# A change to a kernel

A Trainium2 kernel in raw Bass. Each change is traced through the code before it is run; then its result is given, and at the end why.

## The inputs

From the reference program:

~~~python
D_MODEL = 1024
BATCH = 1
SEQ = 256
DEPTH = 1
DEC_BATCH = 1
DEC_SEQ = 1024
PAST_LEN = 256
GRID_W = 64
N_HEADS = 8
HEAD_DIM = 64
V_DIM = 2 * HEAD_DIM
ATTN_WIDTH = N_HEADS * V_DIM
D_HYENA = D_MODEL // 2
HYENA_ORDER = 2
FILTER_EMB = 33
FILTER_HIDDEN = 64
D_FF = 4 * D_MODEL
ROPE_THETA = 10000.0
EPS = 1e-6
Q_BLOCK = 128
DECAY_TARGET = 1e-2
FAST_DECAY_PCT = 0.3
SLOW_DECAY_PCT = 1.5
Q_COLS = N_HEADS * 2 * HEAD_DIM
K_COLS = N_HEADS * 2 * HEAD_DIM
V_COLS = N_HEADS * V_DIM
HY_COLS = 3 * D_HYENA
GATE_COLS = 2 * D_MODEL
IN_COLS = Q_COLS + K_COLS + V_COLS + HY_COLS + GATE_COLS
SPLITS = (Q_COLS, Q_COLS + K_COLS, Q_COLS + K_COLS + V_COLS, Q_COLS + K_COLS + V_COLS + HY_COLS)
kernel_name = "diff_hyena_prefix_dit_step"
~~~

The reference program's inputs, by name, type and shape:

~~~text
x_prompt: float32 [1, 256, 1024]
x_sample: float32 [1, 1024, 1024]
cache_k: float32 [1, 1, 256, 8, 2, 64]
cache_v: float32 [1, 1, 256, 8, 128]
c: float32 [1, 1024]
c_ctx: float32 [1024]
w_ada: float32 [1, 1024, 6144]
b_ada: float32 [1, 6144]
norm1_g: float32 [1, 1024]
norm2_g: float32 [1, 1024]
w_in: float32 [1, 1024, 6656]
lam_q1: float32 [1, 64]
lam_k1: float32 [1, 64]
lam_q2: float32 [1, 64]
lam_k2: float32 [1, 64]
attn_subln_g: float32 [1, 128]
conv_w: float32 [1, 3, 1536]
conv_b: float32 [1, 1536]
filt_w1: float32 [1, 33, 64]
filt_b1: float32 [1, 64]
filt_w2: float32 [1, 64, 64]
filt_b2: float32 [1, 64]
filt_w3: float32 [1, 64, 2048]
filt_freq: float32 [1, 64]
hy_bias: float32 [1, 2, 512]
w_br_attn: float32 [1, 1024, 1024]
w_br_hy: float32 [1, 512, 1024]
w_out: float32 [1, 1024, 1024]
w_up: float32 [1, 1024, 4096]
w_down: float32 [1, 4096, 1024]
final_g: float32 [1024]
~~~

## The kernel

This version passes the check below. Parts that the changes do not touch are left out, as marked.

~~~python
from contextlib import ExitStack, contextmanager
import math
import numpy as np
import concourse.bass as bass
from concourse import mybir
F32 = mybir.dt.float32
F32R = mybir.dt.float32r
ALU = mybir.AluOpType
ACT = mybir.ActivationFunctionType
AX = mybir.AxisListType
P = 128
D = 1024
KD = D // P
CTX, LAT, PAST = 256, 1024, 256
T = CTX + LAT
TT = T // P
SEGS = [(0, CTX), (CTX, LAT)]
CHUNKS = [(0, 256), (256, 512), (768, 512)]
NC = len(CHUNKS)
# ... lines 20 to 23 left out
FF = 4 * D
# ... lines 25 to 27 left out
Q_U, K_U, U_U, G_U = 8, 8, 12, 16
# ... lines 29 to 59 left out
def products(pe, out, w_hi, w_lo, x_hi, x_lo, first, last, loose=False):
# ... lines 61 to 64 left out
    at, m = CHUNKS[c]
# ... lines 66 to 76 left out
def stage_heads(nc, g, h_hi, h_lo, ahead_at, ahead_hi, ahead_lo):
# ... lines 78 to 85 left out
    with stage(nc, "hd") as st:
# ... lines 87 to 129 left out
        def _(sp):
            def load(j):
                if j >= AHEAD + 2:
                    sp.wait_ge(lo_done, j - 1 - AHEAD)
                src = g.d["w_proj"][j // 2 + j % 2 * Q_U] if j < N_QK else g.d["w_v"][j - N_QK]
                sp.dma_start(raw[j % 2][:], src).then_inc(raw_in[j % 2], 16)
# ... lines 136 to 153 left out
            for n in range(N_QK):
# ... lines 155 to 159 left out
                sp.wait_ge(evac, (n + 1) * NC)
# ... lines 161 to 197 left out
        def _(act):
            def weights(j):
                act.wait_ge(raw_in[j % 2], 16 * ((j - AHEAD) // 2 + 1))
                if QUARTERS <= j < N_QK + QUARTERS:
                    act.wait_ge(out_mm, NC * (j - QUARTERS + 1))
                elif j == N_QK + NB * QUARTERS - 1:
                    act.wait_ge(out_mm, QK_O + TT)
                elif j >= N_QK + QUARTERS:
                    act.wait_ge(quarter, j - N_QK - QUARTERS + 1)
                act.activation(w_hi[j % QUARTERS][:], raw[j % 2][:], ACT.Copy).then_inc(hi_done, 1)
# ... lines 208 to 217 left out
            for n in range(N_QK):
# ... lines 219 to 224 left out
                for c, (at, m) in enumerate(CHUNKS):
                    to = at + PAST if n % 2 and c else at
                    act.wait_ge(out_mm, n * NC + c + 1)
# ... lines 228 to 238 left out
        def _(pool):
            def weights(j):
                pool.wait_ge(hi_done, j + 1 - AHEAD)
                pool.tensor_tensor(w_lo[j % QUARTERS][:], raw[j % 2][:], w_hi[j % QUARTERS][:], ALU.subtract
                                   ).then_inc(lo_done, 1)
# ... lines 244 to 353 left out
def stage_attention(nc, g, h_hi, h_lo, w_hi, w_lo, l0_all, ss_all):
# ... lines 355 to 367 left out
    with stage(nc, "at") as st:
# ... lines 369 to 376 left out
        st.sb("first", [P, 4 * KD * P])
# ... lines 378 to 403 left out
        def _(sp):
            def load(j):
                if j >= AHEAD + 2:
                    sp.wait_ge(lo_done, j - 1 - AHEAD)
                sp.dma_start(raw[j % 2][:], g.d["w_proj"][N_QK + j]).then_inc(raw_in[j % 2], 16)
# ... lines 409 to 419 left out
            for u in range(STEPS):
# ... lines 421 to 424 left out
                if n is not None and n >= U_U:
                    sp.wait_ge(evac, NC * (n + 1))
# ... lines 427 to 450 left out
        def _(pool):
# ... lines 452 to 458 left out
            def weights(j):
                pool.wait_ge(hi_done, j + 1 - AHEAD)
                pool.tensor_tensor(w_lo[j % 2][:], raw[j % 2][:], w_hi[j % 2][:], ALU.subtract).then_inc(lo_done, 1)
# ... lines 462 to 471 left out
        def _(pe):
            def projection():
                for n in range(N):
                    if n >= AHEAD:
                        pe.wait_ge(lo_done, n + 1 - AHEAD)
                    for c, (at, m) in enumerate(THIRDS):
                        if n or c:
                            pe.wait_ge(evac, n * NC + c)
# ... lines 480 to 545 left out
        def _(act):
            def weights(j):
                act.wait_ge(raw_in[j % 2], 16 * ((j - AHEAD) // 2 + 1))
                if j >= 2:
                    act.wait_ge(out_mm, NC * (j - 1))
                act.activation(w_hi[j % 2][:], raw[j % 2][:], ACT.Copy).then_inc(hi_done, 1)
            def evacuate(x):
# ... lines 553 to 561 left out
                parts = [(0, m, 0 if n >= U_U else 2)] if c or n >= U_U else [(0, CTX, 1), (CTX, m - CTX, 2)]
# ... lines 563 to 566 left out
            def weigh_middle(n):
# ... lines 568 to 571 left out
                act.wait_ge(evac, NC * (n + 1))
# ... lines 573 to 678 left out
LAT_FT, CTX_FT = LAT // P, CTX // P
FTILES = LAT_FT + CTX_FT
HALF_T = [LAT // 2 // P, CTX // 2 // P]
# ... lines 682 to 697 left out
def filter_units():
    ctx = [(LAT_FT + j, c) for j in range(CTX_FT) for c in range(2)]
    low = [j for j in range(LAT_FT) if j % 2 == 0 and j < LAT_FT // 2 or LAT_FT // 2 <= j < 3 * LAT_FT // 4]
# ... lines 701 to 717 left out
def stage_head(nc, g, h_hi, h_lo, h_at):
# ... lines 719 to 722 left out
    RUN_AT = [x for x, (_, part) in enumerate(RUNS_OF) if part != "even"] + [R]
# ... lines 724 to 738 left out
    with stage(nc, "fd") as st:
        x_at = st.place()
        x_hi, x_lo = (st.sb(f"x{n}", [P, NL, CH], F32R) for n in ("hi", "lo"))
        xc_hi, xc_lo = (st.sb(f"xc{n}", [P, NX, CH], F32R) for n in ("hi", "lo"))
# ... lines 743 to 749 left out
        at = h_at
# ... lines 751 to 771 left out
        at = x_at + 4 * NL * CH
# ... lines 773 to 965 left out
        def _(pool):
# ... lines 967 to 974 left out
            def lower(i, low):
                src, x = SPLITS[i]
                pool.wait_ge(split_hi, i + 1)
                pool.tensor_tensor(lo_of(x), src, hi_of(x), ALU.subtract).then_inc(low, 1)
# ... lines 979 to 1016 left out
        def _(pe):
# ... lines 1018 to 1061 left out
            def unit(m):
# ... lines 1063 to 1075 left out
                parts = [ops] if RUN_AT[u + 1] - RUN_AT[u] == 1 else [ops[2:], ops[:2]]
# ... lines 1077 to 1151 left out
        def _(act):
# ... lines 1153 to 1173 left out
            def first_split(p):
                act.wait_ge(made, PAIR_ORDER.index((0, p)) + 1)
                for i in range(FIRST_AT[p], FIRST_AT[p + 1]):
                    upper(i)
            def square(k):
                act.wait_ge(*x_landed(k))
                act.activation(stream[k % STREAM][:], stream[k % STREAM][:], ACT.Square).then_inc(squared, 1)
# ... lines 1181 to 1188 left out
            def odd_split(p):
                act.wait_ge(made, PAIR_ORDER.index((1, p)) + 1)
# ... lines 1191 to 1193 left out
            def shift(k):
# ... lines 1195 to 1203 left out
                act.wait_ge(shifted, POOL_LOWS.index(k) + 1)
# ... lines 1205 to 1259 left out
            act.wait_ge(made, PAIR_ORDER.index((1, 0)) + 1)
# ... lines 1261 to 1476 left out
def stored_columns(mirror, tile):
    first, L, tile = (CTX, LAT, tile) if tile < HALF_T[0] else (0, CTX, tile - HALF_T[0])
    first += mirror * (L // 2)
    return slice(first + tile * P, first + (tile + 1) * P)
def folded_columns(mirror, tile):
    if not mirror:
        return stored_columns(mirror, tile)
    first, L, tile = (CTX, LAT, tile) if tile < HALF_T[0] else (0, CTX, tile - HALF_T[0])
# ... lines 1485 to 1504 left out
def stage_hyena(nc, g, z, v_at):
    JOBS = [(mirror, tile) for tile in range(HT) for mirror in range(2)]
    LAT_JOBS = 2 * HALF_T[0]
    with stage(nc, "hy") as st:
# ... lines 1509 to 1521 left out
        x1 = [st.over(f"x1{c}", spec_at + c * 4 * T, [P, T]) for c in range(2)] + [
# ... lines 1523 to 1540 left out
        def _(sp):
# ... lines 1542 to 1550 left out
            for c in range(2, CHT):
                sp.dma_start(x1[c][:], g.convT[CHT + c]).then_inc(x1_in, 16)
# ... lines 1553 to 1556 left out
            for c in range(2):
                sp.dma_start(x1[c][:], g.convT[CHT + c]).then_inc(x1_in, 16)
# ... lines 1559 to 1567 left out
        def _(pe):
# ... lines 1569 to 1600 left out
            def forward(o, j, c, tiles, last):
                hi, lo = (e_hi, e_lo) if even_tile(j) == (c == 0) else (o_hi, o_lo)
                unit, at = (2 * j + c, 0) if j < LAT_FT else (FWD_U - 1, 2 * (j - LAT_FT) + c - HALF_T[0])
                m = o * NU + unit
                first = 0 if j < LAT_FT else HALF_T[0]
# ... lines 1606 to 1614 left out
            for o in range(2):
# ... lines 1616 to 1634 left out
                for i in range(HT):
# ... lines 1636 to 1642 left out
                    for x, (q, half) in enumerate(PARTS):
                        hi, lo = (gs_hi, gs_lo) if half else (gc_hi, gc_lo)
# ... lines 1645 to 1818 left out
def stage_merge(nc, g, z, z_at, l0_all, ss_all, early_at, x2, o_first):
# ... lines 1820 to 1829 left out
    with stage(nc, "mg") as st:
# ... lines 1831 to 1833 left out
        st.sb("early", [P, CHT * T + ON_Z * UNITS * VD])
# ... lines 1835 to 1874 left out
        def _(sp):
# ... lines 1876 to 1892 left out
            for n in range(KD):
# ... lines 1894 to 1897 left out
                if n + 2 < KD:
                    sp.wait_ge(summed, NC * (n + 1))
                    load_gates(n + 2, s)
            sp.wait_ge(mm, NC * (KD - 1))
            sp.dma_start(next_raw[:], g.d["w_tail"][0]).then_inc(next_in, 16)
        @block.scalar
        def _(act):
            def weights(n):
                s = n % 2
                act.wait_ge(raw_in[s], 16 * (n // 2 + 1))
                if n >= 2:
                    act.wait_ge(mm, NC * (n - 1))
                act.activation(w_hi[s][:], raw[s][:], ACT.Copy).then_inc(hi_done, 1)
# ... lines 1911 to 1954 left out
        def _(pool):
            def weights(n):
                pool.wait_ge(hi_done, n + 1)
                pool.tensor_tensor(w_lo[n % 2][:], raw[n % 2][:], w_hi[n % 2][:], ALU.subtract).then_inc(lo_done, 1)
            weights(0)
            weights(1)
            for n in range(KD):
                for c, (at, m) in enumerate(CHUNKS):
                    pool.wait_ge(gated, n * NC + c + 1)
# ... lines 1964 to 1966 left out
                    elif c == 0 and n == KD - 1:
                        pool.wait_ge(summed, NC * n)
# ... lines 1969 to 1976 left out
            pool.wait_ge(summed, NC * KD)
        @block.tensor
        def _(pe):
# ... lines 1980 to 2024 left out
            for n in range(1, KD):
                pe.wait_ge(lo_done, n + 1)
                for c in range(NC):
                    pe.wait_ge(gated, (n - 1) * NC + c + 1)
# ... lines 2029 to 2032 left out
        def _(dve):
# ... lines 2034 to 2075 left out
            for n in range(KD):
                dve.wait_ge(sig, n + 1)
                for c, (at, m) in enumerate(CHUNKS):
                    dve.wait_ge(mm, n * NC + c + 1)
# ... lines 2080 to 2089 left out
PARTS_OF = [(0, 2), (1, 3)]
OUT_BANKS = 5
GEMM_BANKS = 4
W_SLOTS = 4
GT = 4
GROUPS = FF // P // GT
PAIRS_UP = FF // P // 2
HK = KD // 2
def out_jobs():
    jobs = [(n, n, c) for n in range(KD) for c in (0, 1)]
    jobs += [(KD + n, n, 2) for n in range(KD)]
    jobs += [(2 * KD + n, n, 3) for n in range(KD)]
    return jobs
def up_products():
    begun = [(0, i, g) for i in (1, 2) for g in range(2)]
    first = [(0, i, 0) for i in (5, 6, 3, 7, 4)]
    early = [(1, 1, 0), (1, 2, 0)]
    second = [(0, i, 1) for i in (5, 6, 3, 7, 4)]
# ... lines 2108 to 2114 stand in the diff
    for i in range(GROUPS):
        last = i == GROUPS - 1
        if last:
            jobs += [(GT * i + n // 2, n, c) for c in C_ORDER for n in range(KD)]
        else:
            jobs += [(GT * i + n // 2, n, c) for n in range(KD) for c in range(NC)]
    return jobs
def stage_tail(nc, g, from_at, m_row, rows_to, next_at, next_raw, next_hi, next_lo):
    OUTS, DOWNS = out_jobs(), down_jobs()
    UPS, EMPTIED = up_products()
    N_OUT = 3 * KD
    N_DOWN = GT * GROUPS
    LAST_OUT = {j: x for x, (j, _, _) in enumerate(OUTS)}
    LAST_DOWN = {j: x for x, (j, _, _) in enumerate(DOWNS)}
    FIRST_LAST = len(DOWNS) - NC * KD
    UP_AT = {job: x for x, job in enumerate(UPS)}
    COPIED = {job: n + 1 for n, job in enumerate(x for x in EMPTIED if x[1] in (1, 5, 6))}
    RECTIFIED = {job: n + 1 for n, job in enumerate(x for x in EMPTIED if x[1] == 4)}
    MIXED = {job: n + 1 for n, job in enumerate(x for x in EMPTIED if x[1] in (2, 3, 7))}
    GROUP_AT = {1: (0, 0), 2: (0, 1), 5: (1, 0), 6: (1, 1), 3: (2, 0), 7: (2, 1), 4: (3, 0)}
    M_LATE = [4, 5, 0, 1, 2, 3, 6, 7]
    SQ0, SQ1 = KD, 3 * KD
    with stage(nc, "tl") as st:
# ... lines 2138 to 2147 left out
        x1 = st.over("x1", x_at, [P, KD, T])
        xr = st.over("xr", x_at, [P, KD, T], F32R)
        block_at = [first_at, first_at + KD * 8 * QUADS[0][1], second_at, second_at + KD * 8 * QUADS[2][1]]
        m_hi, m_lo = ([st.over(f"m{x}{c}", block_at[c] + i * 4 * KD * QUADS[c][1], [P, KD, QUADS[c][1]], F32R)
                       for c in range(NQ)] for i, x in enumerate(("hi", "lo")))
        def factor(name, at, w):
            return [st.over(f"{name}{x}", at + i * 4 * HK * w, [P, HK, w], dt)[:]
                    for i, x, dt in ((0, "hi", F32R), (1, "lo", F32R), (1, "whole", F32))]
        f = {}
        t_at = base
        for p, (c, d) in enumerate(PARTS_OF):
            w = QUADS[c][1]
            size = 8 * HK * w
            f["b11", p], f["b21", p] = (factor(f"{n}{p}", block_at[c] + i * size, w) for i, n in enumerate(("b11", "b21")))
            f["b22", p], f["t1", p] = (factor(f"{n}{p}", block_at[d] + i * size, w) for i, n in enumerate(("b22", "t1")))
            f["t2", p], f["t3", p] = (factor(f"{n}{p}", t_at + i * size, w) for i, n in enumerate(("t2", "t3")))
            t_at += 2 * size
            f["t4", p] = [x[:, HK:KD, QUADS[q][0]:QUADS[q][0] + w] for x, q in ((xr, d), (xr, c), (x1, c))]
        FACTOR = {1: "b11", 2: "b21", 5: "t1", 6: "t2", 3: "b22", 7: "t3", 4: "t4"}
        late_at = base + 2 * 8 * HK * QUADS[0][1]
# ... lines 2168 to 2173 left out
        slot_at = [w_at + slot * (1 + s) for s in range(W_SLOTS)]
        w_hi, w_lo = ([st.over(f"w{x}{s}", slot_at[s] + i * 4 * KD * P, [P, KD, P], F32R) for s in range(W_SLOTS)]
                      for i, x in enumerate(("hi", "lo")))
        w_hi1, w_lo1 = (st.over(f"w{x}one", base + 25600 + i * 4 * KD * P, [P, KD, P], F32R)
                        for i, x in enumerate(("hi", "lo")))
        sums_w = st.over("sumsw", slot_at[0], [P, 4, HK, P])
        g_hi, g_lo = ([st.over(f"g{x}{s}", slot_at[s + 1] + i * 4 * KD * P, [P, 2, HK, P], F32R) for s in range(3)]
                      for i, x in enumerate(("hi", "lo")))
        g_hi.append(st.over("ghi3", g3_at, [P, 1, HK, P], F32R))
        g_lo.append(st.over("glo3", g3_at + 4 * HK * P, [P, 1, HK, P], F32R))
        tmp = x1[:, 0:2]
# ... lines 2185 to 2204 left out
        spread, xm_done, shifted, first_h, first_l, t_made, late_h, a_done = (st.sem(x) for x in (
            "spread", "xm_done", "shifted", "first_h", "first_l", "t_made", "late_h", "a_done"))
        x1_out = [st.sem(f"x1_out{s}") for s in range(3)]
        low = {n: st.sem(f"low_{n}") for n in ("b22", "t1", "t2", "t3", "t4")}
# ... lines 2209 to 2212 left out
        u_in = [[st.sem(f"u_in{s}{k}") for k in range(GT)] for s in range(2)]
# ... lines 2214 to 2216 left out
        def quad(c):
            at, m = QUADS[c]
            return slice(at, at + m)
# ... lines 2220 to 2226 left out
        def source(j):
            if j < N_OUT:
                return j % KD
            if j < N_OUT + 2 * PAIRS_UP:
                u = j - N_OUT
                return KD + 2 * GT * (u // GT) + u % GT
            u = j - N_OUT - 2 * PAIRS_UP
            return KD + 2 * GT * (u // GT) + GT + u % GT
        def landed(j):
            return raw_in[j % 2], 16 * (j // 2 + j % 2)
        def up_cols(job):
            _, i, p = job
            return quad(PARTS_OF[p][i in (3, 7)])
        def sum_cols(q):
            if q < SQ0:
                return q, slice(0, MID)
            return q % KD, quad(1 + q // KD)
        def adds_before_sum(q):
            if q < SQ0:
# ... lines 2246 to 2248 left out
        def _(sp):
            def load(j):
                if 3 <= j <= N_OUT + 1:
                    sp.wait_ge(lo_done, j - 2)
                elif N_OUT + 1 < j <= N_OUT + 2 * PAIRS_UP + 1:
                    q = (j - N_OUT) // 2 - 1
                    sp.wait_ge(sums_made, 4 * q + 4)
                    sp.wait_ge(gl_done, 4 * q + (4 if j % 2 else 1))
                elif j > N_OUT + 2 * PAIRS_UP + 1:
                    sp.wait_ge(lo_done, j - 2 - 2 * PAIRS_UP)
                sp.dma_start(raw[j % 2][:], g.d["w_tail"][source(j)]).then_inc(raw_in[j % 2], 16)
            def keep(n, cols, sem):
                sp.dma_start(g.x1[n, :, cols], x1[:, n, cols]).then_inc(sem, 16)
            def store_u(job):
# ... lines 2263 to 2267 left out
                cols = quad(p)
# ... lines 2269 to 2271 left out
            def load_u(group):
# ... lines 2273 to 2276 left out
                for k in range(GT):
                    u = GT * group + k
# ... lines 2279 to 2281 left out
            def load_rows(rows):
                for x in x1_out:
                    sp.wait_ge(x, 16 * KD)
                for k in rows:
                    sp.dma_start(x2[k][:], g.x1[k]).then_inc(row_in[k], 16)
            load(1)
            sp.dma_start(x1[:], g.d["xT"].rearrange("k p t -> p k t")).then_inc(x_in, 16)
            for j in range(2, 6):
                load(j)
            for n in range(KD):
                sp.wait_ge(added, 2 * n + 2)
                keep(n, slice(0, MID), x1_out[0])
                load(n + 6)
            for c in (2, 3):
                for n in range(KD):
                    sp.wait_ge(added, c * KD + n + 1)
                    keep(n, quad(c), x1_out[c - 1])
                    if (c - 1) * KD + n + 6 <= N_OUT + 1:
                        load((c - 1) * KD + n + 6)
# ... lines 2301 to 2308 stand in the diff
                    load(N_OUT + 2 * q + 2)
                elif (i, p) == (5, 0 if q else 1):
                    load(N_OUT + 2 * q + 3)
                if job == (PAIRS_UP - 1, 5, 0):
                    sp.wait_ge(up_mm, UP_AT[PAIRS_UP - 1, 2, 1] + 1)
                    load_u(0)
# ... lines 2315 to 2325 stand in the diff
                for k in range(KD):
                    sp.wait_ge(scaled, j * KD + k + 1)
                    sp.dma_start(g.y[k, :, columns(c)], x2[k][:, columns(c)]).then_inc(stored, 16)
            sp.wait_ge(stored, 16 * NC * KD)
        @block.scalar
        def _(act):
            def out_weights(j):
                if j >= N_OUT:
                    return
                act.wait_ge(*landed(j))
                if j == 2:
                    act.wait_ge(mm, LAST_OUT[0] + 1)
                elif j == 3:
                    act.wait_ge(m_l, 2 * KD + 2)
                elif j in (4, 5):
                    act.wait_ge(m_l, 2 * KD + 4)
                    if j == 5:
                        act.wait_ge(mm, LAST_OUT[0] + 1)
                elif j > 5:
                    act.wait_ge(mm, LAST_OUT[j - W_SLOTS] + 1)
                act.activation(weight_slot(j)[0][:], raw[j % 2][:], ACT.Copy).then_inc(hi_done, 1)
            def down_weights(j):
                if j >= N_DOWN:
                    return
                act.wait_ge(*landed(N_OUT + 2 * PAIRS_UP + j))
                if j == 0:
                    act.wait_ge(gl_done, 4 * PAIRS_UP - 1)
                elif j < W_SLOTS:
                    act.wait_ge(up_mm, UP_AT[PAIRS_UP - 1, (2, 6, 7)[j - 1], 1] + 1)
                else:
                    act.wait_ge(down_mm, LAST_DOWN[j - W_SLOTS] + 1)
                act.activation(w_hi[j % W_SLOTS][:], raw[j % 2][:], ACT.Copy).then_inc(hi_done, 1)
            def up_weights(q, i):
                if q >= PAIRS_UP:
                    return
                if q == 0 and i < 3:
                    act.wait_ge(mm, LAST_OUT[N_OUT - 3 + i] + 1)
                if i == 0:
                    act.wait_ge(*landed(N_OUT + 2 * q))
                    src = raw[0][:].rearrange("p (h k) c -> p h k c", h=2)
                elif i == 3:
                    act.wait_ge(*landed(N_OUT + 2 * q + 1))
                    src = raw[1][:, HK:].rearrange("p (h k) c -> p h k c", h=1)
                else:
                    act.wait_ge(sums_made, 4 * q + 2 * i)
                    src = sums_w[:, 2 * i - 2:2 * i]
                if q:
                    act.wait_ge(up_mm, UP_AT[q - 1, (2, 6, 7, 4)[i], 1] + 1)
                act.activation(g_hi[i][:], src, ACT.Copy).then_inc(gh_done, 1)
            def square(q):
                n, cols = sum_cols(q)
                act.wait_ge(added, adds_before_sum(q))
                if q == 0:
                    act.wait_ge(mm, LAST_OUT[1] + 1)
                if q >= 2:
                    act.wait_ge(summed, q - 1)
                act.activation(sq[q % 2][:, 0:cols.stop - cols.start], x1[:, n, cols], ACT.Square).then_inc(sq_done, 1)
# ... lines 2383 to 2386 left out
            def shift(c, k):
                act.wait_ge(xm_done, c * KD + k + 1)
                act.activation(x1[:, k, quad(c)], x1[:, k, quad(c)], ACT.Identity,
                               bias=g.mod[:, SHIFT2 + k, QUAD_SEG[c]:QUAD_SEG[c] + 1]).then_inc(shifted, 1)
            def first_upper(p, h):
                c = PARTS_OF[p][0]
                act.wait_ge(shifted, c * KD + HK * (h + 1))
                act.activation(f["b21" if h else "b11", p][0], x1[:, HK * h:HK * h + HK, quad(c)], ACT.Copy
                               ).then_inc(first_h, 1)
            def late_upper(name, p):
                d = PARTS_OF[p][1]
                hi, _, src = f[name, p]
                if name == "b22":
                    act.wait_ge(shifted, (d + 1) * KD)
                    src = x1[:, HK:KD, quad(d)]
                else:
                    act.wait_ge(t_made, 4 * p + ("t1", "t2", "t3", "t4").index(name) + 1)
                if name == "t4":
                    act.wait_ge(low["b22"], p + 1)
                act.activation(hi, src, ACT.Copy).then_inc(late_h, 1)
            def empty(job):
                q, i, p = job
                if i in (2, 3, 7):
                    return
                w = QUADS[PARTS_OF[p][0]][1]
                act.wait_ge(up_mm, UP_AT[job] + 1)
                src = up_bank[i][p][:, 0:w]
                if i == 4:
                    if q:
                        act.wait_ge(u_stored[1][p], 16 * q)
                    out = u_out[:, 1, up_cols(job)]
                    act.activation(out, src, ACT.Relu).then_inc(rectified, 1)
                    act.wait_ge(rectified, RECTIFIED[job])
                    act.activation(out, out, ACT.Square).then_inc(squared, 1)
                    return
                if i == 1 and q == 0:
                    act.wait_ge(t_made, 4 * p + 3)
                elif i == 6:
                    act.wait_ge(mixed, MIXED[q, 2, p])
                elif q:
                    act.wait_ge(mixed, MIXED[q - 1, 3 if i == 1 else 7, p])
                act.activation(tmp[:, int(i == 5), quad(p)], src, ACT.Copy).then_inc(copied, 1)
            def prepare(job):
                q, i, p = job
                if (i, p) == (5, 0):
                    up_weights(q + 1, 0)
                elif (i, p) == (6, 1):
                    up_weights(q + 1, 1)
                elif (i, p) == (4, 1):
                    up_weights(q + 1, 2)
                    up_weights(q + 1, 3)
            def split_u(group, part=None):
# ... lines 2439 to 2441 left out
                elif group >= 2:
                    act.wait_ge(down_mm, LAST_DOWN[GT * (group - 1) - 1] + 1)
                for k in range(GT) if part is None else part:
                    act.wait_ge(u_in[s][k], 16 * (group // 2 + 1))
                    act.activation(u_hi[s][:, k], u_raw[s][:, k], ACT.Copy).then_inc(u_h, 1)
            def final_square(y, n, cols):
# ... lines 2448 to 2450 left out
                elif y == 0:
                    act.wait_ge(u_l, 2 * GROUPS - 2)
                    act.wait_ge(u_l2, 2 * GROUPS - 2)
                act.activation(fsq[:, y % 2, cols], x2[n][:, cols], ACT.Square).then_inc(sq_done, 1)
            for k in range(KD):
                for c in (0, 1):
                    act.activation(m_hi[c][:, k], m_row[k][:, quad(c)], ACT.Copy).then_inc(m_h, 1)
                if k == 2:
                    out_weights(1)
            for i, k in enumerate(M_LATE):
                for c in (2, 3):
                    act.activation(m_hi[c][:, k], m_row[k][:, quad(c)], ACT.Copy).then_inc(m_h, 1)
                if i in (1, 3):
                    out_weights(2 + i // 2)
            for n in range(KD):
                out_weights(n + W_SLOTS)
                square(n)
            at = [slice(c.start // P, c.stop // P) for c in map(quad, range(NQ))]
            deviation(0, at[0])
            deviation(1, at[1])
            out_weights(KD + W_SLOTS)
            out_weights(KD + W_SLOTS + 1)
            for k in range(KD):
                shift(0, k)
            out_weights(KD + W_SLOTS + 2)
            for h in range(2):
                first_upper(0, h)
            for k in range(KD):
                shift(1, k)
# ... lines 2480 to 2493 stand in the diff
                    deviation(2, at[2])
                elif j >= 2:
                    for k in range(4 * j - 8, 4 * j - 4):
                        shift(2, k)
                square(2 * KD + j)
            late_upper("b22", 0)
            late_upper("t1", 0)
            square(2 * KD + 4)
            up_weights(0, 0)
            late_upper("t2", 0)
# ... lines 2504 to 2530 stand in the diff
                    down_weights(0)
                    down_weights(1)
                    split_u(0, (0, 1))
                elif job == (PAIRS_UP - 1, 6, 1):
                    split_u(0, (2, 3))
            down_weights(2)
            down_weights(3)
            split_u(1)
            for x, (j, n, c) in enumerate(DOWNS):
                if LAST_DOWN[j] == x:
                    down_weights(j + W_SLOTS)
                    if j % GT == GT - 1 and j // GT + 2 < GROUPS:
                        split_u(j // GT + 2)
# ... lines 2544 to 2549 left out
            deviation(NQ + NC - 1, tiles(C_ORDER[-1]))
        @block.gpsimd
        def _(pool):
            def weights(j):
                if j >= N_OUT + N_DOWN:
                    return
                pool.wait_ge(hi_done, j)
                hi, lo = weight_slot(j)
                s = j % 2
                pool.tensor_tensor(lo[:], raw[s][:], hi[:], ALU.subtract).then_inc(lo_done, 1)
            def up_weights(q, i):
                if q >= PAIRS_UP:
                    return
                pool.wait_ge(gh_done, 4 * q + i + 1)
                if i == 0:
                    src = raw[0][:].rearrange("p (h k) c -> p h k c", h=2)
                elif i == 3:
                    src = raw[1][:, HK:].rearrange("p (h k) c -> p h k c", h=1)
# ... lines 2568 to 2581 stand in the diff
                    pool.wait_ge(up_mm, UP_AT[PAIRS_UP - 1, 3, 1] + 1)
                elif group == 1:
                    for p in range(2):
                        for r in range(2):
                            pool.wait_ge(u_stored[r][p], 16 * PAIRS_UP)
                else:
                    pool.wait_ge(down_mm, LAST_DOWN[GT * (group - 1) - 1] + 1)
                for k in (1, 3):
                    pool.wait_ge(u_h, GT * group + k + 1)
# ... lines 2591 to 2615 stand in the diff
                weights(N_OUT + j)
                if j % GT == 3 and j // GT + 1 < GROUPS:
                    lower_u(j // GT + 1)
            pool.wait_ge(lo_done, N_OUT - 1 + N_DOWN)
        @block.tensor
        def _(pe):
            def out_free(x):
                if x >= OUT_BANKS:
                    pe.wait_ge(added, x - OUT_BANKS + 1)
            def out_part(x, k):
                j, n, c = OUTS[x]
                hi, lo = weight_slot(j)
                return products(pe, bank[x % OUT_BANKS][:, 0:QUADS[c][1]], hi[:, k], lo[:, k], m_hi[c][:, k],
# ... lines 2629 to 2644 left out
            def up(job):
                q, i, p = job
                w = QUADS[PARTS_OF[p][0]][1]
                s, at = GROUP_AT[i]
                pe.wait_ge(gl_done, 4 * q + s + 1)
                if q == 0:
                    if i in (1, 2):
                        pe.wait_ge(first_l, 2 * p + i)
                    else:
                        pe.wait_ge(low[FACTOR[i]], p + 1)
# ... lines 2655 to 2671 left out
                hi, lo, _ = f[FACTOR[i], p]
                for k in range(HK):
                    mm_ = products(pe, up_bank[i][p][:, 0:w], g_hi[s][:, at, k], g_lo[s][:, at, k], hi[:, k], lo[:, k],
                                  i in (1, 2, 5) and k == 0, i in (4, 2, 3) and k == HK - 1, True)
                mm_.then_inc(up_mm, 1)
            def down_free(x):
                if x >= GEMM_BANKS:
                    pe.wait_ge(f_added, x - GEMM_BANKS + 1)
                else:
                    pe.wait_ge(mixed, MIXED[PAIRS_UP - 1, 3 if x >= 2 else 2, 1])
            def down(x):
# ... lines 2683 to 2686 left out
                pe.wait_ge(lo_done, N_OUT + j)
# ... lines 2688 to 2737 left out
            token_sums(1, NQ + NC - 1, SQ1 + KD * NC, tiles(C_ORDER[-1]))
            spread_out(1, NQ + NC - 1, tiles(C_ORDER[-1]))
        @block.vector
        def _(dve):
            def out_add(x):
                _, n, c = OUTS[x]
                dve.wait_ge(mm, x + 1)
                s = QUAD_SEG[c]
                dve.scalar_tensor_tensor(out=x1[:, n, quad(c)], in0=bank[x % OUT_BANKS][:, 0:QUADS[c][1]],
                                         scalar=g.mod[:, GATE1 + n, s:s + 1], in1=x1[:, n, quad(c)],
                                         op0=ALU.mult, op1=ALU.add).then_inc(added, 1)
            def sum_up(q):
                _, cols = sum_cols(q)
                dve.wait_ge(sq_done, q + 1)
                src = sq[q % 2][:, 0:cols.stop - cols.start]
                if q in (0, KD, 2 * KD):
                    dve.tensor_copy(acc[:, cols], src).then_inc(summed, 1)
                else:
                    dve.wait_ge(summed, q)
                    dve.tensor_tensor(acc[:, cols], acc[:, cols], src, ALU.add).then_inc(summed, 1)
# ... lines 2758 to 2768 left out
            def modulate(c, k):
# ... lines 2770 to 2773 left out
                dve.scalar_tensor_tensor(out=x1[:, k, quad(c)], in0=x1[:, k, quad(c)], scalar=a[:, k, s:s + 1],
                                         in1=norm_bank[c][:, 0:m], op0=ALU.mult, op1=ALU.mult).then_inc(xm_done, 1)
            def tokens(name, p):
                c, d = PARTS_OF[p]
                top, bottom = x1[:, 0:HK], x1[:, HK:KD]
                t1, t2 = f["t1", p][2], f["t2", p][2]
                if name == "t1":
                    dve.wait_ge(shifted, d * KD + HK)
                    ins = dve.tensor_tensor(t1, top[:, :, quad(d)], top[:, :, quad(c)], ALU.subtract)
                elif name == "t3":
                    ins = dve.tensor_tensor(f["t3", p][2], bottom[:, :, quad(d)], top[:, :, quad(d)], ALU.subtract)
                elif name == "t2":
                    dve.wait_ge(shifted, d * KD + KD)
                    dve.wait_ge(t_made, 4 * p + 1)
                    ins = dve.tensor_tensor(t2, bottom[:, :, quad(d)], t1, ALU.subtract)
                else:
                    dve.wait_ge(t_made, 4 * p + 2)
                    dve.wait_ge(first_l, 2 * p + 2)
                    ins = dve.tensor_tensor(bottom[:, :, quad(c)], bottom[:, :, quad(c)], t2, ALU.subtract)
                ins.then_inc(t_made, 1)
            def first_lower(p, h):
# ... lines 2795 to 2803 stand in the diff
                    return
                for s in range(2):
                    dve.wait_ge(*landed(N_OUT + 2 * q + s))
                if q:
                    dve.wait_ge(gl_done, 4 * q - 1)
                else:
                    dve.wait_ge(mm, LAST_OUT[N_OUT - W_SLOTS] + 1)
                a11, a12 = raw[0][:, 0:HK], raw[0][:, HK:]
                a21, a22 = raw[1][:, 0:HK], raw[1][:, HK:]
                s1, s2, s4, s3 = (sums_w[:, i] for i in range(4))
                dve.tensor_tensor(s1, a21, a22, ALU.add).then_inc(sums_made, 1)
                dve.wait_ge(sums_made, 4 * q + 1)
                dve.tensor_tensor(s2, s1, a11, ALU.subtract).then_inc(sums_made, 1)
                dve.wait_ge(sums_made, 4 * q + 2)
                dve.tensor_tensor(s4, a12, s2, ALU.subtract).then_inc(sums_made, 1)
                dve.tensor_tensor(s3, a11, a21, ALU.subtract).then_inc(sums_made, 1)
            def empty(job):
                q, i, p = job
                if i in (1, 5, 6, 4):
                    return
                w = QUADS[PARTS_OF[p][0]][1]
                r = int(i == 7)
                out = u_out[:, r, up_cols(job)]
                dve.wait_ge(up_mm, UP_AT[job] + 1)
                dve.wait_ge(copied, COPIED[q, {2: 1, 3: 6, 7: 5}[i], p])
                if q and i in (2, 7):
                    dve.wait_ge(u_stored[r][p], 16 * q)
                dve.tensor_tensor(out, up_bank[i][p][:, 0:w], tmp[:, r, quad(p)], ALU.add).then_inc(mixed, 1)
                dve.wait_ge(mixed, MIXED[job])
                dve.scalar_tensor_tensor(out=out, in0=out, scalar=0.0, in1=out, op0=ALU.max, op1=ALU.mult
                                         ).then_inc(made, 1)
            def lower_u(group, part=(0, 2)):
                s = group % 2
                if group == 0:
                    dve.wait_ge(up_mm, UP_AT[PAIRS_UP - 1, 3, 1] + 1)
                elif group == 1:
                    for p in range(2):
                        for r in range(2):
                            dve.wait_ge(u_stored[r][p], 16 * PAIRS_UP)
                else:
                    dve.wait_ge(down_mm, LAST_DOWN[GT * (group - 1) - 1] + 1)
                for k in part:
                    dve.wait_ge(u_h, GT * group + k + 1)
                    dve.tensor_tensor(u_lo[s][:, k], u_raw[s][:, k], u_hi[s][:, k], ALU.subtract).then_inc(u_l2, 1)
            def down_add(x):
# ... lines 2849 to 2851 left out
                if x < NC * KD:
                    dve.wait_ge(row_in[n], 16)
                else:
                    dve.wait_ge(f_added, x - NC * KD + 1)
# ... lines 2856 to 2858 left out
            def final_sum(y, cols, first):
                dve.wait_ge(sq_done, SQ1 + y + 1)
                if first:
# ... lines 2862 to 2878 left out
            for k in range(KD):
                for c in (0, 1):
                    dve.wait_ge(m_h, 2 * k + c + 1)
                    dve.tensor_tensor(m_lo[c][:, k], m_row[k][:, quad(c)], m_hi[c][:, k], ALU.subtract).then_inc(m_l, 1)
            dve.wait_ge(a_done, 1)
            for i, k in enumerate(M_LATE):
                for c in (2, 3):
                    dve.wait_ge(m_h, 2 * KD + 2 * i + c - 1)
                    dve.tensor_tensor(m_lo[c][:, k], m_row[k][:, quad(c)], m_hi[c][:, k], ALU.subtract).then_inc(m_l, 1)
                if i == 4:
                    dve.wait_ge(x_in, 16)
                    out_add(0)
                    out_add(1)
            for n in range(1, KD):
                out_add(2 * n)
                out_add(2 * n + 1)
                sum_up(n - 1)
            sum_up(KD - 1)
            scale_of(0, quad_tiles(0))
            scale_of(1, quad_tiles(1))
            out_add(2 * KD)
            out_add(2 * KD + 1)
            for k in range(KD):
                modulate(0, k)
            out_add(2 * KD + 2)
            for k in range(KD):
                modulate(1, k)
            out_add(2 * KD + 3)
            for h in range(2):
                first_lower(0, h)
            sum_up(SQ0)
            out_add(2 * KD + 4)
# ... lines 2911 to 2921 stand in the diff
                out_add(3 * KD + n)
                sum_up(2 * KD + n - 1)
                for k in range(4 * n - 4, 4 * n):
                    modulate(2, k)
            out_add(3 * KD + 3)
            sum_up(2 * KD + 2)
            tokens("t1", 0)
            out_add(3 * KD + 4)
            sum_up(2 * KD + 3)
            tokens("t2", 0)
# ... lines 2932 to 2962 stand in the diff
                if job == (PAIRS_UP - 1, 2, 1):
                    lower_u(0, (0,))
                elif job == (PAIRS_UP - 1, 7, 1):
                    lower_u(0, (2,))
# ... lines 2967 to 2973 stand in the diff
                y = x - FIRST_LAST
                b, n = divmod(y, KD)
                down_add(x)
                if y:
                    before, k = divmod(y - 1, KD)
                    final_sum(y - 1, columns(C_ORDER[before]), k == 0)
                if b and n == 1:
                    scale_of(NQ + b - 1, tiles(C_ORDER[b - 1]))
                if b and 3 <= n < KD - 1:
                    for k in (2 * n - 6, 2 * n - 5):
                        finish(b - 1, k)
            final_sum(NC * KD - 1, columns(C_ORDER[-1]), False)
            scale_of(NQ + NC - 1, tiles(C_ORDER[-1]))
            for k in range(KD):
                finish(NC - 1, k)
def build(nc, d, scratch="Internal"):
# ... lines 2990 to 3002 left out
    g.u, g.x1 = dram("s_u", (FF // P, P, T)), dram("s_x1", (KD, P, T))
    g.y, g.new_k, g.new_v = d["y"], d["new_k"], d["new_v"]
    with stage(nc, "all") as st:
# ... lines 3006 to 3013 left out
        with stage(nc, "h") as hs:
            h_at = hs.place()
            h_hi = hs.sb("hi", [P, KD, T], F32R)
            h_lo = hs.sb("lo", [P, KD, T], F32R)
            ahead = stage_head(nc, g, h_hi, h_lo, h_at)
            first = stage_heads(nc, g, h_hi, h_lo, *ahead)
            v_at = stage_attention(nc, g, h_hi, h_lo, *first, l0_all, ss_all)
        with stage(nc, "z") as zs:
            z_at = zs.place()
            z = [zs.sb(n, [P, HT, CH]) for n in ("F", "M")]
            early = stage_hyena(nc, g, z, v_at)
            handed = stage_merge(nc, g, z, z_at, l0_all, ss_all, *early)
# ... lines 3026 to 3048 left out
def frequencies(L):
    if L == CTX:
        return np.concatenate([np.arange(0, L, 2), np.arange(1, L, 2)])
    low = [np.arange(at, L // 2, step) for at, step in ((0, 4), (2, 4), (1, 2))]
# ... lines 3053 to 3065 left out
def two_parts(a):
    a = np.ascontiguousarray(a, dtype=np.float32)
    hi = rounded(a)
# ... lines 3069 to 3181 left out
~~~

## The check

Each version is built for the chip and then run in the instruction-level simulator with its race detector on. The run must end, and the outputs must be finite and agree with the reference within bounds. A version can fail by a data race, a semaphore race, a deadlock, NaN or inf, wrong values, a read of memory that it has not written, or a refusal by the build. The simulator fills memory that was never written with NaN and refuses most reads of bytes that still belong to an earlier tile. The race detector takes semaphore waits and drains, with what follows from them, as order. Queue order serves between TensorE's matmuls and transposes, except in the row-tile case below; on another engine it does not order a compute instruction's write after an earlier compute instruction's read, whatever the distance. It also counts as data races, when nothing orders them, two engines on one PSUM bank and 32-partition quadrant, reads included; two matmuls from different row tiles of one tiling mode into one bank and quadrant; and two Pool instructions in which different Q7 cores both read or both write the same 16 partitions, the cores being counted from each operand's start partition. A wait on an engine's compute instruction covers its earlier compute instructions. Most reads of SBUF or PSUM bytes last written under another tensor's name are refused, padding included.

## Change 1, to the kernel above

~~~diff
--- before.py
+++ after.py
@@ -2108,7 +2108,8 @@
     rest = [(q, i, g) for q in range(1, PAIRS_UP) for i in (1, 2, 5, 6, 3, 7, 4) for g in range(2)]
     rest = [x for x in rest if x not in early]
     last = [(PAIRS_UP - 1, i, g) for i in (1, 2, 5, 3, 6, 7, 4) for g in range(2)]
-    parts = [(0, i, 0) for i in (1, 2, 5, 6, 3, 7, 4)] + early + [(0, i, 1) for i in (1, 2, 5, 6, 3, 7, 4)]
+    parts = [(0, i, 0) for i in (1, 2, 5, 6, 3, 7, 4)] + [(0, i, 1) for i in (1, 2)] + early
+    parts += [(0, i, 1) for i in (5, 6, 3, 7, 4)]
     return begun + first + early + second + rest[:-len(last)] + last, parts + rest
 def down_jobs():
     jobs = []
@@ -2301,8 +2302,10 @@
             for job in UPS:
                 q, i, p = job
                 if (q, i, p) == (PAIRS_UP - 1, 3, 0):
+                    load(N_OUT + 2 * PAIRS_UP + 2)
                     sp.wait_ge(up_mm, UP_AT[PAIRS_UP - 1, 3, 1] + 1)
                     load_rows(range(HK))
+                    load(N_OUT + 2 * PAIRS_UP + 3)
                 if i in (3, 4):
                     store_u(job)
                 if (i, p) == (2, 1):
@@ -2315,11 +2318,11 @@
                 elif job == (PAIRS_UP - 1, 7, 1):
                     sp.wait_ge(up_mm, UP_AT[PAIRS_UP - 1, 7, 1] + 1)
                     load_rows(range(HK, KD))
-                    load(N_OUT + 2 * PAIRS_UP + 2)
             first = N_OUT + 2 * PAIRS_UP
             load_u(1)
             for j in range(3, N_DOWN):
-                load(first + j)
+                if j > 3:
+                    load(first + j)
                 if j % GT == 3 and j // GT + 2 < GROUPS:
                     load_u(j // GT + 2)
             for j, c in enumerate(C_ORDER):
@@ -2480,14 +2483,13 @@
             out_weights(KD + W_SLOTS + 3)
             for h in range(2):
                 first_upper(1, h)
-            square(SQ0)
-            square(SQ0 + 1)
-            out_weights(2 * KD)
-            square(SQ0 + 2)
-            for n in range(3, KD):
+            for n in range(4):
                 square(SQ0 + n)
-                if n < 6:
-                    out_weights(2 * KD + n - 2)
+            for n in range(4, KD):
+                if n < KD - 1:
+                    out_weights(KD + W_SLOTS + n)
+                square(SQ0 + n)
+            out_weights(KD + W_SLOTS + KD - 1)
             for j in range(4):
                 out_weights(2 * KD + W_SLOTS + j)
                 if j == 0:
@@ -2504,27 +2506,28 @@
             square(2 * KD + 5)
             late_upper("t3", 0)
             square(2 * KD + 6)
+            square(2 * KD + 7)
             up_weights(0, 1)
-            late_upper("t4", 0)
-            square(2 * KD + 7)
+            empty((0, 1, 0))
             up_weights(0, 2)
             up_weights(0, 3)
             deviation(3, at[3])
-            empty((0, 1, 0))
+            empty((0, 5, 0))
+            late_upper("t4", 0)
             for k in range(KD):
                 shift(3, k)
-                if k == 4:
-                    empty((0, 5, 0))
-            empty((0, 6, 0))
+                if k == 3:
+                    empty((0, 6, 0))
             late_upper("b22", 1)
             prepare((0, 5, 0))
             late_upper("t1", 1)
             late_upper("t2", 1)
             empty((0, 4, 0))
             late_upper("t3", 1)
+            empty((0, 1, 1))
             empty((1, 1, 0))
             late_upper("t4", 1)
-            for job in EMPTIED[9:]:
+            for job in EMPTIED[11:]:
                 empty(job)
                 prepare(job)
                 if job == (PAIRS_UP - 1, 5, 1):
@@ -2568,14 +2571,6 @@
                 else:
                     src = sums_w[:, 2 * i - 2:2 * i]
                 pool.tensor_tensor(g_lo[i][:], src, g_hi[i][:], ALU.subtract).then_inc(gl_done, 1)
-            def late_lower(name, p, at):
-                hi, lo, src = f[name, p]
-                if name == "b22":
-                    src = x1[:, HK:KD, quad(PARTS_OF[p][1])]
-                elif name == "t1":
-                    pool.wait_ge(t_made, 4 * p + 2)
-                pool.wait_ge(late_h, 5 * p + at)
-                pool.tensor_tensor(lo, src, hi, ALU.subtract).then_inc(low[name], 1)
             def lower_u(group):
                 s = group % 2
                 if group == 0:
@@ -2591,25 +2586,18 @@
                     pool.tensor_tensor(u_lo[s][:, k], u_raw[s][:, k], u_hi[s][:, k], ALU.subtract).then_inc(u_l, 1)
             for j in range(1, N_OUT):
                 weights(j)
-            late_lower("b22", 0, 1)
-            up_weights(0, 0)
-            late_lower("t1", 0, 2)
-            up_weights(0, 1)
-            late_lower("t3", 0, 4)
-            up_weights(0, 2)
-            up_weights(0, 3)
+            for i in range(4):
+                up_weights(0, i)
             up_weights(1, 0)
-            late_lower("b22", 1, 1)
-            late_lower("t1", 1, 2)
-            late_lower("t3", 1, 4)
             for i in (1, 2, 3):
                 up_weights(1, i)
             for q in range(2, PAIRS_UP):
                 for i in range(4):
                     up_weights(q, i)
             weights(N_OUT)
+            weights(N_OUT + 1)
             lower_u(0)
-            for j in range(N_OUT + 1, N_OUT + 4):
+            for j in range(N_OUT + 2, N_OUT + 4):
                 weights(j)
             lower_u(1)
             for j in range(4, N_DOWN + GT):
@@ -2795,9 +2783,11 @@
                 hi, lo, _ = f["b21" if h else "b11", p]
                 dve.wait_ge(first_h, 2 * p + h + 1)
                 dve.tensor_tensor(lo, x1[:, HK * h:HK * h + HK, quad(p)], hi, ALU.subtract).then_inc(first_l, 1)
-            def late_lower(name, p, at):
+            def late_lower(name, p):
                 hi, lo, src = f[name, p]
-                dve.wait_ge(late_h, 5 * p + at)
+                if name == "b22":
+                    src = x1[:, HK:KD, quad(PARTS_OF[p][1])]
+                dve.wait_ge(late_h, 5 * p + ("b22", "t1", "t2", "t3", "t4").index(name) + 1)
                 dve.tensor_tensor(lo, src, hi, ALU.subtract).then_inc(low[name], 1)
             def weight_sums(q):
                 if q >= PAIRS_UP:
@@ -2911,11 +2901,12 @@
             sum_up(SQ0 + 1)
             for h in range(2):
                 first_lower(1, h)
+            sum_up(SQ0 + 2)
+            sum_up(SQ0 + 3)
             for n in range(5, KD):
                 out_add(2 * KD + n)
-                sum_up(SQ0 + n - 3)
-            for q in range(2 * KD - 3, 2 * KD):
-                sum_up(q)
+                sum_up(SQ0 + n - 1)
+            sum_up(SQ0 + KD - 1)
             out_add(3 * KD)
             scale_of(2, quad_tiles(2))
             for n in (1, 2):
@@ -2932,31 +2923,39 @@
             tokens("t3", 0)
             out_add(3 * KD + 5)
             sum_up(2 * KD + 4)
-            tokens("t4", 0)
-            weight_sums(0)
+            late_lower("t1", 0)
             out_add(3 * KD + 6)
             sum_up(2 * KD + 5)
-            late_lower("t2", 0, 3)
+            weight_sums(0)
+            out_add(3 * KD + 7)
+            late_lower("t2", 0)
             sum_up(2 * KD + 6)
-            late_lower("t4", 0, 5)
-            out_add(3 * KD + 7)
             sum_up(2 * KD + 7)
             scale_of(3, quad_tiles(3))
+            late_lower("b22", 0)
+            late_lower("t3", 0)
+            tokens("t4", 0)
             for k in range(KD):
                 modulate(3, k)
                 if k == 3:
                     empty((0, 2, 0))
+                    late_lower("t4", 0)
+                elif k == 5:
+                    empty((0, 3, 0))
+                    empty((0, 7, 0))
             tokens("t1", 1)
             tokens("t2", 1)
+            late_lower("t1", 1)
             tokens("t3", 1)
-            empty((0, 3, 0))
-            empty((0, 7, 0))
+            late_lower("t2", 1)
+            empty((0, 2, 1))
+            late_lower("b22", 1)
+            late_lower("t3", 1)
             tokens("t4", 1)
-            late_lower("t2", 1, 3)
-            late_lower("t4", 1, 5)
+            late_lower("t4", 1)
             empty((1, 2, 0))
             weight_sums(1)
-            for job in EMPTIED[9:]:
+            for job in EMPTIED[11:]:
                 empty(job)
                 if job[1:] == (2, 1) and job[0]:
                     weight_sums(job[0] + 1)
@@ -2967,7 +2966,7 @@
             for x in range(len(DOWNS)):
                 j, n, c = DOWNS[x]
                 if x < FIRST_LAST:
-                    if x % (NC * KD) == 2 and j // GT + 1 < GROUPS:
+                    if x % (NC * KD) == (2 if x >= NC * KD else 15) and j // GT + 1 < GROUPS:
                         lower_u(j // GT + 1)
                     down_add(x)
             for x in range(FIRST_LAST, len(DOWNS)):
~~~

### Trace

1. Hunks, in order.
- `parts` puts (0,1,1),(0,2,1) before `early`. This touches EMPTIED, COPIED and MIXED.
- SP moves two `load` calls of down weights. This touches `raw`.
- The tail `load(first + j)` is skipped at j = 3.
- ACT reorders squares, `out_weights`, `empty` and `late_upper("t4", 0)`, and EMPTIED is sliced at 11.
- Pool loses `late_lower` with its `t_made` wait, and takes `weights(N_OUT + 1)` earlier.
- DVE `late_lower` drops `at`, computes the `late_h` count from the name, and takes over b22, t1 and t3.
- DVE reorders sums, adds, lowers, tokens and empties.
- `lower_u` moves from x = 2 to x = 15 for the first group.

2. EMPTIED by hand: indices 0 to 6 are (0,1,0),(0,2,0),(0,5,0),(0,6,0),(0,3,0),(0,7,0),(0,4,0). Indices 7 and 8 are (0,1,1),(0,2,1), and 9 and 10 are (1,1,0),(1,2,0). The slice [11:] begins at (0,5,1). COPIED gives (0,1,0)=1, (0,5,0)=2, (0,6,0)=3, (0,1,1)=4, (1,1,0)=5. ACT issues exactly that order. MIXED gives (0,2,0)=1, (0,3,0)=2, (0,7,0)=3, (0,2,1)=4, (1,2,0)=5, and DVE issues that order. The counts agree with the issue order.

3. ACT out weights: previously 16, then 17, 18, 19. Now `KD + W_SLOTS + n` at n = 4, 5, 6 gives 16, 17, 18, and the last call gives 12 + 7 = 19. The set is the same. `out_weights(16)` waits `mm` for LAST_OUT[12] + 1 = 21. PE product 20 needs `added` 16, long reached, so no cycle forms there.

4. The middle sums: DVE does sum_up(8), (9), first_lower(1, h), (10), (11), then out_add(21) and sum_up(12). Square(11) needs the add of tile 19, which DVE issued before. Square(12) needs add 20, also issued. At n = 7, sum_up(14) follows out_add(23), while ACT's out_weights(18) before it needs `mm` 23. The order holds, and sum_up(15) closes the run.

5. Can DVE reach the late block? Square(2KD + 7) needs `added` 32, thus out_add(31). DVE issues out_add(31) after `weight_sums(0)`, whose `mm` wait is LAST_OUT[20] + 1 = 29. PE product 31 needs `added` 27. ACT puts t3's upper before square 22, and `late_lower("t3", 0)` needs only `late_h` 4. No cycle shows up to `tokens("t4", 0)`.

6. The `late_h` counts: ACT issues b22, t1, t2, t3, t4 for p = 0, then the same for p = 1. The name index + 1 gives 1 to 5 and 6 to 10, which matches.

7. `late_lower("t1", p)` moved to DVE. Its `lo` and `whole` share an address: `factor` gives `(1, "lo", F32R), (1, "whole", F32)`. Pool had waited `t_made` for 4p + 2 so that `tokens("t2")`, which reads t1 whole, was over. The DVE form waits only on `late_h` 5p + 2, for which ACT needed `t_made` 4p + 1. For p = 1 the lower is issued right behind `tokens("t2", 1)`. Is the old read ordered before the overwrite? No printed wait says so. The in-place lower itself reads those same bytes first. The passing version has the same form at `tokens("t4", 1)` followed by `late_lower("t2", 1, 3)`, where `late_h` 8 does not imply `t_made` 8. A race report here is therefore possible but not assured. This stays open as a candidate.

8. The t2 factor. `tokens("t4", p)` computes `bottom[:, :, quad(c)] - t2` with `t2 = f["t2", p][2]`, the whole. Before the change, t4's tokens preceded `late_lower("t2", p, ...)` for both p. After it, the DVE order for p = 0 is `tokens("t2", 0)`, `tokens("t3", 0)`, `late_lower("t1", 0)`, `weight_sums(0)`, out_add(31), `late_lower("t2", 0)`, sum_up(22), sum_up(23), `scale_of(3)`, `late_lower("b22", 0)`, `late_lower("t3", 0)`, then `tokens("t4", 0)`. The t2 lower writes `lo` = whole − hi over the whole's bytes. Does anything write the whole back? Only `tokens("t2")` writes it, once per p. So `tokens("t4", 0)` reads a rounding residue under the name `t20whole`, from bytes last written as `t20lo`.

9. Is that access ordered, so that it would be met as a name fault and not as a race? sum_up(23) waits `summed` 23, the increment of sum_up(22), which follows the t2 lower on DVE. That wait covers the lower, so at p = 0 the read is ordered after the overwrite on every schedule. The check refuses most reads of bytes last written under another tensor's name. Without that refusal, t4 would be x − residue in place of x − t2, and the outputs would be wrong.

10. p = 1 repeats it: `late_lower("t2", 1)` stands before `tokens("t4", 1)`, with `empty((0, 2, 1))` between, whose `mixed` wait at least covers earlier DVE work.

11. Remaining places. tmp slot 0 at (0,1,0) waits `t_made` 3, past the top-row reads of t1. SP's load at (PAIRS_UP−1,3,0) waits `lo_done` N_OUT, met by Pool's `weights(N_OUT)`, and load +3 waits N_OUT + 1, met by the added early `weights(N_OUT + 1)`, which stands before `lower_u(0)`. The PE waits of lines 2655 to 2671 are left out and cannot be judged.

12. Weighing: the certain fault is the read of t2 whole after its low part replaced it, the first p = 0 occurrence being inside the tail. The earlier t1 overwrite on DVE might be reported first as a race, but a like pattern was accepted before. The forecast is a refused read of bytes holding another tensor's data, with a data race as the second candidate and wrong values as the third.

Verdict before the run: it reads memory that it has not written, or goes out of bounds (chance of passing: 3 in 100).

### Result

The version read memory that it had not written, or went out of bounds.

~~~text
RuntimeError: Attempt to read data for sbuf tensor tl_t20whole_16571 (id: 238) accessed memory that's potentially conflicting with
  - tl_t20lo_16570 (line 44, 
~~~

## Trying a fix

Step 8 found it: `tl_t20whole_16571`, id 238, is the tensor read by `tokens("t4", 0)`; `tl_t20lo_16570` is the conflicting name, after which the message is cut. Step 10's twin moves too, and waits order the reads of steps 7 and 8 before the overwrites.

~~~diff
--- before.py
+++ after.py
@@ -2788,4 +2788,8 @@
                 if name == "b22":
                     src = x1[:, HK:KD, quad(PARTS_OF[p][1])]
+                elif name == "t1":
+                    dve.wait_ge(t_made, 4 * p + 2)
+                elif name == "t2":
+                    dve.wait_ge(t_made, 4 * p + 4)
                 dve.wait_ge(late_h, 5 * p + ("b22", "t1", "t2", "t3", "t4").index(name) + 1)
                 dve.tensor_tensor(lo, src, hi, ALU.subtract).then_inc(low[name], 1)
@@ -2929,4 +2933,5 @@
             weight_sums(0)
             out_add(3 * KD + 7)
+            tokens("t4", 0)
             late_lower("t2", 0)
             sum_up(2 * KD + 6)
@@ -2935,5 +2940,4 @@
             late_lower("b22", 0)
             late_lower("t3", 0)
-            tokens("t4", 0)
             for k in range(KD):
                 modulate(3, k)
@@ -2948,9 +2952,9 @@
             late_lower("t1", 1)
             tokens("t3", 1)
+            tokens("t4", 1)
             late_lower("t2", 1)
             empty((0, 2, 1))
             late_lower("b22", 1)
             late_lower("t3", 1)
-            tokens("t4", 1)
             late_lower("t4", 1)
             empty((1, 2, 0))
~~~

For each p, `tokens("t4", p)` now reads t2 whole before the low part replaces it, and t1, t2, t3, t4 keep their `t_made` counts. The new waits ask only for counts from earlier Vector instructions, so they close no cycle. The main risk is a second fault after the old stop, in the regrouped empties or in the left-out TensorE waits around the early products. Chance of passing: 77 in 100.

The patched version passed the check.

The run confirms that the reordered version passes the whole check; the patched version was not run on a chip. The patch cures the fault: both t4 subtractions read t2 itself. It keeps the rest of the change and gives up only the later place of `tokens("t4", p)`. The two `t_made` waits were not tested apart from the move, so their need is not proven.

## Why change 1 failed

The deciding rule is the check's: most reads of bytes last written under another tensor's name are refused, and this Vector read of t2 whole is one of them. The shared offset comes from `factor`. Before the change `tokens("t4", p)` stood ahead of the t2 lower for both p, which protected the read.

A chip would be harmed (not run): t4 would become x minus a rounding residue.

The trace in hindsight. The cause was reached. Steps 8 and 9 decided it and hold: the order of `late_lower("t2", 0)` and `tokens("t4", 0)`, and the wait that orders them. Recounted, these also hold: EMPTIED slice 11, `mm` 21, 23 and 29, `late_h` 1 to 10, `lo_done` N_OUT and N_OUT + 1.

The adds that step 4 gives to squares 11 and 12, and step 5's `added` 32, rest on `adds_before_sum`, whose body is partly left out. Step 11 leaves PE waits open because their lines are left out.

Step 7's doubt about the t1 lower behind `tokens("t2", 1)` is not settled by the patched version, which adds a `t_made` wait there. The p = 1 t2 fault of step 10 is mended there too; no run shows it separately.

To carry over. When a lowering that overwrites its own source in place, or a reader of that source, moves to another point or engine, list every reader of the unsplit value on each pass and confirm that it is issued, and ordered where needed, before the overwrite.
